# A change to a kernel

A Trainium2 kernel in raw Bass for eight cores. Each change is traced through the code before it is run; then its result is given, and at the end why.

## The inputs

From the reference program:

~~~python
D_MODEL = 2048
BATCH = 4
SEQ = 2048
DEPTH = 1
HEAD_DIM = 64
ATTN_SCALE = HEAD_DIM ** -0.5
SWA_Q_HEADS = 16
SWA_KV_HEADS = 2
SWA_WINDOW = 128
SWA_BLOCK = 128
MOBA_HEADS = 16
MOBA_BLOCK = 256
MOBA_TOPK = 3
MOBA_Q_CHUNK = 16
N_GROUPS = 4
EXPERTS_PER_GROUP = 4
N_EXPERTS = N_GROUPS * EXPERTS_PER_GROUP
D_EXPERT = 512
TOPK_IN_GROUP = 2
EPS = 1e-6
SWA_Q_DIM = SWA_Q_HEADS * HEAD_DIM
SWA_KV_DIM = SWA_KV_HEADS * HEAD_DIM
MOBA_DIM = MOBA_HEADS * HEAD_DIM
IN_COLS = SWA_Q_DIM + 2 * SWA_KV_DIM + 3 * MOBA_DIM + 2 * D_MODEL
kernel_name = "hybrid_swa_moba_hier_moe"
def setup_inputs(seed: int = 0) -> dict:
    key = jax.random.key(seed)
    ks = jax.random.split(key, 20)
    nrm = lambda k, shape, fan: jax.random.normal(k, shape, jnp.float32) * fan ** -0.5
    gain = lambda k, n: 1.0 + 0.1 * jax.random.normal(k, (n,), jnp.float32)
    return {
        "x": jax.random.normal(ks[0], (BATCH, SEQ, D_MODEL), jnp.float32),
        "g_mix": gain(ks[1], D_MODEL),
        "w_in": nrm(ks[2], (D_MODEL, IN_COLS), D_MODEL),
        "q_norm_swa": gain(ks[3], HEAD_DIM),
        "k_norm_swa": gain(ks[4], HEAD_DIM),
        "sinks": jax.random.normal(ks[5], (SWA_Q_HEADS,), jnp.float32),
        "q_norm_moba": gain(ks[6], HEAD_DIM),
        "k_norm_moba": gain(ks[7], HEAD_DIM),
        "w_up_swa": nrm(ks[8], (SWA_Q_DIM, D_MODEL), SWA_Q_DIM),
        "w_up_moba": nrm(ks[9], (MOBA_DIM, D_MODEL), MOBA_DIM),
        "w_out": nrm(ks[10], (D_MODEL, D_MODEL), D_MODEL),
        "g_ffn": gain(ks[11], D_MODEL),
        "w_router_group": nrm(ks[12], (D_MODEL, N_GROUPS), D_MODEL),
        "w_router_expert": nrm(ks[13], (N_GROUPS, D_MODEL, EXPERTS_PER_GROUP), D_MODEL),
        "w_gate_e": nrm(ks[14], (N_EXPERTS, D_MODEL, D_EXPERT), D_MODEL),
        "w_up_e": nrm(ks[15], (N_EXPERTS, D_MODEL, D_EXPERT), D_MODEL),
        "w_down_e": nrm(ks[16], (N_EXPERTS, D_EXPERT, D_MODEL), D_EXPERT),
    }
~~~

## The kernel

This version passes the check below. Parts that the changes do not touch are left out, as marked.

~~~python
import numpy as np
import ml_dtypes
from collections import Counter
from contextlib import ExitStack
import concourse.bass as bass
import concourse.mybir as mybir
from concourse.bass_utils import run_bass_kernel_spmd
F32 = mybir.dt.float32
BF16 = mybir.dt.bfloat16
U8 = mybir.dt.uint8
I32 = mybir.dt.int32
ALU = mybir.AluOpType
AF = mybir.ActivationFunctionType
AX = mybir.AxisListType
NPBF = ml_dtypes.bfloat16
D = 2048
NOWN = 1024
NKV = 2048
EPS = 1e-6
SCALE = 0.125
BIG = 32768.0
IN_COLS = 8448
# ... lines 23 to 29 stand in the diff
        self.passed = dict(passed or {})
    def wait_ge(self, sem, count):
        if count > self.passed.get(id(sem), 0):
            self.engine.wait_ge(sem, count)
            self.passed[id(sem)] = count
    def branch(self):
        return Waits(self.engine, self.passed)
def _split3(a):
    a = a.astype(np.float64)
    hi = a.astype(NPBF)
    r = a - hi.astype(np.float64)
    mid = r.astype(NPBF)
    r = r - mid.astype(np.float64)
    lo = r.astype(NPBF)
    return hi, mid, lo
def _const_tables():
    c = {}
    c["ident_bf"] = np.eye(128, dtype=np.float32).astype(NPBF)
    c["ident_f"] = np.eye(128, dtype=np.float32)
    bd = np.zeros((128, 128), np.float32)
    bd[:64, :64] = 1.0 / 64
    bd[64:, 64:] = 1.0 / 64
    c["bd64"] = bd.astype(NPBF)
    k = np.arange(128)[:, None].astype(np.float64)
    q = np.arange(128)[None, :].astype(np.float64)
    da = q - k
    da = np.where(da >= 0, da, 1e9)
    db = q + 128 - k
    db = np.where(db < 128, db, 1e9)
    c["dsw"] = np.concatenate([db, da], axis=1).astype(np.float32)
    c["mneg"] = np.where(q >= k, 0.0, -1e9).astype(NPBF)
    i = np.arange(NOWN)
    tq = (512 * (i // 256) + i % 256 - 768).astype(np.float64)
    tk = np.concatenate([tq - 256, tq])
    tabq = np.zeros((16, 6, NOWN), NPBF)
    tabk = np.zeros((16, 14, NKV), NPBF)
    ind = (np.arange(NKV)[None, :] // 256 == np.arange(8)[:, None]).astype(np.float32)
    for h in range(16):
        s = SLOPES[h]
        a = _split3(-s * tq / SCALE)
        b = _split3(s * tk / SCALE)
        for i in range(3):
            tabq[h, i] = a[i]
            tabq[h, 3 + i] = 1.0
            tabk[h, 8 + i] = 1.0
# ... lines 75 to 81 stand in the diff
def _percore_tables(hf):
    pb = np.full((128, 8, 8), -1e30, np.float32)
    for t in range(8):
        own = t // 2
        for n in range(8):
            if n == 4 + own:
                pb[:, t, n] = 1e30
            elif n < 4 and n <= own and (hf == 1 or n >= 1):
                pb[:, t, n] = 0.0
            elif 4 <= n < 4 + own:
                pb[:, t, n] = 0.0
    pv = np.full((128, 1), float(hf), np.float32)
# ... lines 94 to 98 left out
NR = 9
def attention_plan():
# ... lines 101 to 125 left out
    def load_wcols(c0):
        load = n["wload"]
        n["wload"] += 1
        put("load_w", load=load, slice=c0 // 128, jobs=slot_jobs[load % 4])
# ... lines 130 to 175 left out
    def fm_job(slot, half, lo, width, gain, outs, after=None):
        st = {}
        tiles = [1, 3, 5, 7] if half == "edge" else [(8 if half == "own" else 0) + t for t in range(lo // 128, (lo + width) // 128)]
        def step(k0):
            def fn():
                if k0 == 0:
                    st.update(new_job())
                slot_jobs[slot[0] % 4] = st["job"] + 1
                put("proj", k0=k0, job=st["job"], bank=st["bank"], free=st["free"], load=slot[0], half=half, lo=lo, width=width,
# ... lines 185 to 210 left out
    def finish_block(b, last_pv, branch, p, cols, parity, sink):
        def ln():
            put("den_ln", b=b, pv=last_pv, parity=parity, sink=sink)
        def mult():
            put("attn_out", b=b, branch=branch, p=p, cols=cols, parity=parity)
        ends.append((b, ln))
        ends.append((b, mult))
# ... lines 218 to 240 left out
    def swa_q_jobs(p):
        slot = []
        def ld():
            slot.append(load_wcols(C_QA + p * 128))
# ... lines 245 to 247 left out
        for h in range(2):
            jobs.append(fm_job(slot, "own", h * 512, 512, 0, [(("QS", p % 2, 0, h * 512), 0, 128)]))
# ... lines 250 to 279 left out
    def gate_steps(p):
        def g1():
            flush_to(pushed[0])
            put("gate", p=p, kmean=n["kmean"], hn=max(hn_of[("QA", 2 * (p % 2))], hn_of[("QA", 2 * (p % 2) + 1)]), free=bank2_free[0])
# ... lines 284 to 410 left out
    todo = [(pos, st) for pos, job in todo for st in flatten([job])]
# ... lines 412 to 458 left out
ROUTE_DGL, ROUTE_MASK, ROUTE_DSL, ROUTE_ALL = 4, 22, 26, 39
def output_plan():
# ... lines 461 to 469 left out
    def load_wo(slot):
        if wo_seq:
            cg = wo_seq.pop(0)
            n["load%d" % slot] += 1
            slot_of[cg] = slot
            put("load_wo", slot=slot, cg=cg, mm=n["mm"])
# ... lines 476 to 512 left out
    for pas, (t_lo, t_hi) in enumerate(((0, 4), (4, 6), (6, 8))):
        nb = 8 if pas == 0 else 4
        for ci in range(8):
            cg = (ci + (0, 5, 2)[pas]) % 8
            slot = slot_of[cg]
            for t in range(t_lo, t_hi):
# ... lines 519 to 521 left out
                put("wo", slot=slot, loads=n["load%d" % slot], t=t, cg=cg, bank=bank, no=no, free=free(bank))
# ... lines 523 to 528 left out
            if ci < 5:
                load_wo(slot)
# ... lines 531 to 549 left out
def routed_plan():
# ... lines 551 to 563 left out
    def gather(G):
        for k in range(16):
            b, free = pair()
            put("gather", G=G, k=k, bank=b, free=free)
            bank_free[b] = [("X_act" if k % 2 == 0 else "X_dve", 8 * G + k // 2 + 1)]
        b, free = pair()
        put("slot_w", G=G, bank=b, free=free)
        bank_free[b] = [("slot_w", G + 1)]
    def onehot_turn(G):
        b, free = pair()
        put("onehot_turn", G=G, bank=b, free=free)
        bank_free[b] = [("O_act", G + 1), ("O_dve", G + 1)]
# ... lines 576 to 583 left out
    def gateup(x):
        for fp in range(2):
            for u in range(2):
                for f in range(2):
                    i = n["slice"]
                    n["slice"] += 1
                    for lo in (0, 8):
                        put("gateup", x=x, fp=fp, u=u, f=f, lo=lo, slice=i, loaded=slice_loaded(i))
                        if combq:
                            combine(*combq.pop(0))
            put("hidden", x=x, fp=fp)
# ... lines 595 to 609 left out
    put("onehot", G=0)
# ... lines 611 to 613 left out
    for G in range(4):
        for e4 in range(4):
            x = G * 4 + e4
            gateup(x)
            assert not combq
            if e4 == 0 and G > 0:
                onehot_turn(G)
            if e4 == 2 and G < 3:
                put("onehot", G=G + 1)
            if e4 == 3 and G < 3:
                gather(G + 1)
            down(x)
    return plan, start
def build_program():
    nc = bass.Bass("TRN2", target_bir_lowering=False)
    es = ExitStack()
    def din(name, shape, dt):
        return nc.dram_tensor(name, list(shape), dt, kind="ExternalInput").ap()
    xs = din("xs", [NKV, D], F32)
    win_d = din("win", [66, 128, 2048], F32)
    wv_d = din("wv", [4, 128, 4096], F32)
    wup_d = din("wup", [16, 128, 2048], F32)
    wo_d = din("wo", [8, 128, 4096], F32)
    w_r = din("w_r", [D, 32], F32)
    wexp_d = din("wexp", [192, 128, 2048], F32)
# ... lines 639 to 645 stand in the diff
    sinks_bc = din("sinks_bc", [128, 16], F32)
    ident_bf_d = din("ident_bf", [128, 128], BF16)
    ident_f_d = din("ident_f", [128, 128], F32)
    bd64_d = din("bd64", [128, 128], BF16)
    dsw_d = din("dsw", [128, 256], F32)
    mneg_d = din("mneg", [128, 128], BF16)
    tabq_d = din("tabq", [16, 6, NOWN], BF16)
    tabk_d = din("tabk", [16, 14, NKV], BF16)
    pastbias_d = din("pastbias", [128, 64], F32)
    pvcol_d = din("pvcol", [128, 1], F32)
    y = nc.dram_tensor("y", [NOWN, D], F32, kind="ExternalOutput").ap()
    y_v = y.rearrange("(t p) d -> p t d", p=128)
    xs_own = xs[NOWN:NKV, :].rearrange("(t p) d -> p t d", p=128)
    arena = es.enter_context(nc.sbuf_tensor("arena", [128, ARENA], U8))
    psum = es.enter_context(nc.psum_tensor("psum", [128, 4096], F32))
    def PS(b, lo=0, hi=512):
        return psum[:, b * 512 + lo:b * 512 + hi]
    def PSB(b, lo=0, hi=1024):
        return psum[:, b * 512:(b + 1) * 512].bitcast(BF16)[:, lo:hi]
    class Region:
# ... lines 666 to 669 left out
        def alloc(self, shape, dt, at=None):
            nb = {F32: 4, BF16: 2, I32: 4}[dt]
            n = int(np.prod(shape[1:])) * nb
            n32 = (n + 31) // 32 * 32
            off = self.off if at is None else at
            assert off + n32 <= self.size, (off, n32, self.size)
            if at is None:
                self.off += n32
            v = arena[:, self.base + off:self.base + off + n].bitcast(dt)
            if len(shape) == 3:
                v = v.rearrange("p (a b) -> p a b", b=shape[2])
            return v
    CONST_SZ = 7680
    R1_SZ = 65536
    R2_SZ = 32768
    RC = Region(0, CONST_SZ)
    R1 = Region(CONST_SZ, R1_SZ)
    R2 = Region(CONST_SZ + R1_SZ, R2_SZ)
    R3 = Region(CONST_SZ + R1_SZ + R2_SZ, ARENA - CONST_SZ - R1_SZ - R2_SZ)
    ident_bf = RC.alloc([128, 128], BF16)
# ... lines 690 to 696 stand in the diff
    pvcol = RC.alloc([128, 1], F32)
    pastbias = RC.alloc([128, 64], F32)
    dsw = RC.alloc([128, 256], F32)
    Tsw = [RC.alloc([128, 256], F32) for _ in range(2)]
    mneg = RC.alloc([128, 128], BF16)
    ss1 = RC.alloc([128, 16], F32)
    ln1 = RC.alloc([128, 16], F32)
    rs1 = RC.alloc([128, 16], F32)
    const_loads = [(ident_bf, ident_bf_d), (ident_f, ident_f_d), (bd64, bd64_d), (gcols, gcols_d), (expsink, sinks_bc),
                   (pvcol, pvcol_d), (pastbias, pastbias_d), (dsw, dsw_d), (mneg, mneg_d), (ustrict, ustrict_d), (iota, iota_d)]
    ALL_CONST = 16 * len(const_loads)
    hTp = R1.alloc([128, 16, 1024], BF16)
# ... lines 709 to 738 left out
    xt = [R2.alloc([128, D], F32, at=i * 8192) for i in range(3)] + [R3.alloc([128, D], F32, at=off_KA + 4096)]
    gbc = R2.alloc([128, D], F32, at=3 * 8192)
    xn = [R3.alloc([128, D], BF16, at=off_KA - 8192 + i * 4096) for i in range(2)]
    junk = R3.alloc([128, D], BF16, at=off_KA)
    by_name = {"QA": QA, "KA": KA, "KS": KS, "QS": QS}
    gslot = [[R3.alloc([128, 16, 128], BF16, at=(i * 2 + j) * 4096) for j in range(2)] for i in range(2)]
    upair = [R3.alloc([128, 16, 128], BF16, at=16384 + i * 4096) for i in range(2)]
    uslot = [[upair[i][:, j * 8:j * 8 + 8, :] for j in range(2)] for i in range(2)]
    x1 = R1.alloc([128, 8, D], F32, at=0)
    R3.reset(24576)
    sga = [R3.alloc([128, 512], F32) for _ in range(2)]
    sgb = [R3.alloc([128, 512], F32) for _ in range(2)]
    tmul = [R3.alloc([128, 512], F32) for _ in range(2)]
    off_merged = R3.off
    mergedT = R3.alloc([128, 16, 1024], BF16)
    off_wo = R3.off
    woslot = [R3.alloc([128, 16, 256], BF16) for _ in range(2)]
    woslot.append(R3.alloc([128, 16, 256], BF16, at=16384))
    ring = [R3.alloc([128, 2048], BF16, at=i * 4096) for i in range(NR)]
    assert NR * 4096 <= off_merged
    R2.reset()
# ... lines 760 to 766 stand in the diff
    P = R3.alloc([128, 8, 256], BF16)
    hid = [R3.alloc([128, 4, 256], BF16) for _ in range(2)]
    off_hidend = R3.off
    R3.reset(off_wo + 2 * 8192)
    wr_sb = R3.alloc([128, 16, 32], F32)
    LT = [R3.alloc([128, 128], F32) for _ in range(2)]
    L_all = R3.alloc([128, 8, 32], F32)
    assert R3.off <= off_wo + 3 * 8192
    R3.reset(off_hidend)
    sg = [R3.alloc([128, 512], F32) for _ in range(2)]
    comb = R3.alloc([128, 8, 16], F32)
    Mb = R3.alloc([128, 8, 16], BF16)
    pos = R3.alloc([128, 8, 16], BF16)
# ... lines 780 to 788 left out
    rt_small = [R3.alloc([128, 8, 16], F32, at=off_hidend - 4096 + i * 512) for i in range(7)]
    assert R3.off <= R3.size, (R3.off, R3.size)
    gbc2 = R3.alloc([128, D], F32, at=7 * 4096)
    h2f = [h2[:, 4:6, :].rearrange("p a b -> p (a b)").bitcast(F32), R3.alloc([128, D], F32, at=0),
           R3.alloc([128, D], F32, at=off_X), R3.alloc([128, D], F32, at=off_X + 8192)]
    h2Tf = [h2[:, 6:8, :].rearrange("p a b -> p (a b)").bitcast(F32).rearrange("p (a b) -> p a b", b=128),
            R3.alloc([128, 16, 128], F32, at=8192), R3.alloc([128, 16, 128], F32, at=off_X + 16384),
            R3.alloc([128, 16, 128], F32, at=off_X + 24576)]
    h2T = R3.alloc([128, 16, 1024], BF16, at=off_X)
    hidT = R3.alloc([128, 4, 1024], BF16, at=off_Y)
# ... lines 799 to 802 left out
    sem = {}
# ... lines 804 to 814 left out
    signals("proj", "norm_square", "norm_sum", "norm_ln", "norm_exp", "norm_out", "kmean", "v_out", "sv_out")
    signals("sinks", "table", "score", "exp", "table_mult", "pv", "den_ln", "den_exp", "attn_out")
    signals("ones", "kmean_bf", "gate_mm", "gate_add", "gate_max", "sel", "sel_stage", "sel_turn", "sel_out")
    signals("gate_proj", "sigmoid", "gate_mult", "merged")
    signals("wo_mm", "x1_add", "h2_sum", "h2_ln", "h2_rs", "h2_scaled", "h2_turn", "h2T_act", "h2T_dve", "h2_bf",
            "router_mm", "router_copy", "router_turn", "logits")
    signals("route", "route_exp", "route_mm", "flag")
    signals("onehot", "gather_mm", "X_act", "X_dve", "slot_w_mm", "slot_w", "onehot_turn", "O_act", "O_dve", "slice_used", "silu", "hid",
            "Y_act", "Y_dve", "combine_mm", "y_add")
    signals("h2_all_turn", "h2_all", "dense_gate_mm", "dense_silu", "dense_hid", "dense_mm", "dense_add")
    def norm_dst(out, width):
        (name, i, row, col), lo, hi = out
        if name == "KS":
# ... lines 828 to 833 stand in the diff
            if kind == "x_turn":
                i = s["i"]
                w.wait_ge(sem["const_loaded"], ALL_CONST)
                w.wait_ge(sem["x_scaled"], i + 1)
                for k in range(16):
                    if k == 0:
                        w.wait_ge(sem["hT_lo"], i)
                    if k == 8:
                        w.wait_ge(sem["hT_hi"], i)
                    r = e.transpose(out=PSB(6 + k // 8, (k % 8) * 128, (k % 8 + 1) * 128), in_=xn[i % 2][:, k * 128:(k + 1) * 128],
                                    identity=ident_bf)
                    if k == 7:
                        r.then_inc(sem["x_turn_lo"], 1)
                r.then_inc(sem["x_turn_hi"], 1)
            elif kind == "proj":
                slot = s["load"] % 4
# ... lines 850 to 852 left out
                if s["k0"] == 0:
                    w.wait_ge(sem["w_loaded%d" % slot], 16 * (s["load"] // 4 + 1))
# ... lines 855 to 858 left out
                for k in range(s["k0"], s["k0"] + 4):
                    rhs = src[:, k] if s["half"] == "edge" else src[:, k, s["lo"]:s["lo"] + s["width"]]
                    r = e.matmul(PS(s["bank"], 0, s["width"]), lhsT=wslot[slot][:, k, :], rhs=rhs, start=(k == 0), stop=(k == 15))
# ... lines 862 to 876 left out
            elif kind == "sv_proj":
                t, slot = s["t"], s["load"] % 4
                src, tc = (hTp, t * 128) if t < 8 else (hTo, (t - 8) * 128)
                w.wait_ge(sem["w_loaded%d" % slot], 16 * (s["load"] // 4 + 1))
# ... lines 881 to 884 left out
                for k in range(16):
                    r = e.matmul(PS(s["bank"], s["j"] * 128, (s["j"] + 1) * 128), lhsT=src[:, k, tc:tc + 128], rhs=wslot[slot][:, k, :],
# ... lines 887 to 895 left out
            elif kind == "gate":
# ... lines 897 to 970 left out
    def tensor_gates(e, w):
        for it in range(32):
# ... lines 973 to 990 left out
            for bank, wt, at in ((bya, uslot[st][0], attn_swa), (byb, uslot[st][1], attn_moba)):
                for k in range(8):
                    r = e.matmul(PS(bank), lhsT=wt[:, k, :], rhs=at[:, k, tl:tl + 512], start=(k == 0), stop=(k == 7))
                r.then_inc(sem["gate_proj"], 1)
    def tensor_output(e, w):
        for s in out_plan:
            kind = s["kind"]
            if kind == "wo":
                slot, t, bank = s["slot"], s["t"], s["bank"]
                w.wait_ge(sem["wo_loaded%d" % slot], 16 * s["loads"])
# ... lines 1001 to 1004 left out
                for k in range(16):
                    r = e.matmul(PS(bank, 0, 256), lhsT=mergedT[:, k, t * 128:(t + 1) * 128], rhs=woslot[slot][:, k, :],
# ... lines 1007 to 1034 left out
        w.wait_ge(sem["route"], ROUTE_MASK)
        e.matmul(PS(0, 0, 128), lhsT=ustrict, rhs=Mb.rearrange("p t e -> p (t e)"), start=True, stop=False)
        e.matmul(PS(0, 0, 128).rearrange("p (g h e) -> p g h e", h=2, e=16)[:, :, 1, :], lhsT=onesb, rhs=Mv[:, :, 0, :],
                 start=False, stop=True)
        e.matmul(PS(1, 0, 128), lhsT=onesb, rhs=Mb.rearrange("p t e -> p (t e)"), start=True, stop=True).then_inc(sem["route_mm"], 1)
    def tensor_routed(e, w, part):
        for s in part:
            kind = s["kind"]
            if kind == "gather":
                G, k, b = s["G"], s["k"], s["bank"]
                w.wait_ge(sem["onehot"], G + 1)
                for name, count in s["free"]:
                    w.wait_ge(sem[name], count)
                if G == 0:
                    w.wait_ge(sem["h2_bf"], 8)
                for tg in range(4):
# ... lines 1051 to 1057 stand in the diff
                G, b = s["G"], s["bank"]
                w.wait_ge(sem["route"], ROUTE_ALL)
                for name, count in s["free"]:
                    w.wait_ge(sem[name], count)
                for tg in range(4):
                    for ep in range(2):
                        c0 = (tg * 2 + ep) * 6
                        for th in range(2):
                            t = tg * 2 + th
                            r = e.matmul(PS(b, c0, c0 + 6), lhsT=P[:, t, ep * 128:(ep + 1) * 128],
                                         rhs=wsp[:, t, (G * 4 + ep * 2) * 3:(G * 4 + ep * 2 + 2) * 3], start=(th == 0), stop=(th == 1))
                r.then_inc(sem["slot_w_mm"], 1)
            elif kind == "onehot_turn":
                for name, count in s["free"]:
                    w.wait_ge(sem[name], count)
                for ep in range(2):
                    for t in range(8):
                        r = e.transpose(out=PSB(s["bank"] + ep, t * 128, (t + 1) * 128), in_=P[:, t, ep * 128:(ep + 1) * 128],
                                        identity=ident_bf)
                    r.then_inc(sem["onehot_turn"], 1)
            elif kind == "gateup":
                x, fp, u, f, lo = s["x"], s["fp"], s["u"], s["f"], s["lo"]
                e4, bank, i = x % 4, s["fp"] * 2 + s["u"], s["slice"]
                if lo == 0:
                    w.wait_ge(sem[s["loaded"][0]], s["loaded"][1])
                    w.wait_ge(sem["silu"] if u == 0 else sem["hid"], 2 * (x - 1) + fp + 1)
                    w.wait_ge(sem["X_act"], 8 * (x // 4 + 1))
# ... lines 1085 to 1091 stand in the diff
            elif kind == "down":
                x, n, b, i = s["x"], s["n"], s["bank"], s["slice"]
                w.wait_ge(sem[s["loaded"][0]], s["loaded"][1])
                for name, count in s["free"]:
                    w.wait_ge(sem[name], count)
                Wv = ring[i % NR].rearrange("p (c d) -> p c d", d=512)
                for pr in range(2):
                    for fc in range(4):
                        w.wait_ge(sem["hid"], 2 * x + fc // 2 + 1)
                        r = e.matmul(PS(b + pr), lhsT=hid[x % 2][:, fc, pr * 128:(pr + 1) * 128], rhs=Wv[:, fc, :],
                                     start=(fc == 0), stop=(fc == 3))
                r.then_inc(sem["slice_used"], 1)
# ... lines 1104 to 1114 left out
    def tensor_dense(e, w):
        for t in range(8):
            for hh in range(2):
                w.wait_ge(sem["h2_all"], 2 * t + hh - 1)
                for k in range(8):
                    r = e.transpose(out=PSB(hh, k * 128, (k + 1) * 128), in_=h2[:, t, (hh * 8 + k) * 128:(hh * 8 + k + 1) * 128],
# ... lines 1121 to 1123 left out
        for x in range(16):
            for fp in range(2):
                base = x * 12 + fp * 4
                for f in range(2):
                    for n in range(2):
                        g = (x * 4 + fp * 2 + f) * 2 + n
                        for bank, i in ((n * 2, base + f), (n * 2 + 1, base + 2 + f)):
# ... lines 1131 to 1133 left out
                            Wv = ring[i % NR].rearrange("p (k f) -> p k f", f=128)
                            for k in range(16):
                                r = e.matmul(PS(bank), lhsT=Wv[:, k, :], rhs=h2T[:, k, n * 512:(n + 1) * 512], start=(k == 0), stop=(k == 15))
                            r.then_inc(sem["dense_gate_mm"], 1)
            for n in range(4):
# ... lines 1139 to 1142 left out
                Wv = ring[i % NR].rearrange("p (c d) -> p c d", d=512)
                for t in range(8):
                    m = (x * 4 + n) * 8 + t
                    w.wait_ge(sem["dense_add"], m - 3)
                    for fc in range(4):
                        r = e.matmul(PS(4 + m % 4), lhsT=hidT[:, fc, t * 128:(t + 1) * 128], rhs=Wv[:, fc, :], start=(fc == 0), stop=(fc == 3))
# ... lines 1149 to 1161 left out
    def scalar_attention(e, w):
        w.wait_ge(sem["init"], 1)
        for s in plan:
# ... lines 1165 to 1183 left out
                e.activation(out=sqb[i % 2][:, 0:width], in_=PS(s["bank"], 0, width), func=AF.Square).then_inc(sem["norm_square"], 1)
# ... lines 1185 to 1193 left out
            elif kind == "sv_out":
                w.wait_ge(sem["const_loaded"], ALL_CONST)
                w.wait_ge(sem["proj"], s["job"] + 1)
                for g in range(2):
                    for j, t in enumerate(s["tiles"]):
                        place = 3 * (t // 2) if t < 8 else 3 * ((t - 8) // 2) + 1 + t % 2
                        dst = VS[g][:, place, :].rearrange("p (a b) -> p a b", b=64)[:, 0:3:2, :]
                        src = PS(s["bank"], j * 128 + g * 64, j * 128 + g * 64 + 64).unsqueeze(1).to_broadcast([128, 2, 64])
# ... lines 1202 to 1250 left out
    def scalar_output(e, w):
        for s in out_plan:
            kind = s["kind"]
            if kind == "h2_norm":
# ... lines 1255 to 1260 left out
                e.activation(out=h2[:, t, :], in_=x1[:, t, :], func=AF.Square, accum_out=ss2[:, t:t + 1]).then_inc(sem["h2_sum"], 1)
# ... lines 1262 to 1265 left out
            elif kind == "h2_turn":
# ... lines 1267 to 1271 left out
                    e.activation(out=h2Tf[i][:, q4 * 4:(q4 + 1) * 4, :], in_=PS(bank).rearrange("p (a b) -> p a b", b=128),
                                 func=AF.Copy).then_inc(sem["h2T_act"], 1)
                if q4 == 3:
                    w.wait_ge(sem["h2_scaled"], t + 1)
                    e.activation(out=h2[:, t, :], in_=h2f[i], func=AF.Copy).then_inc(sem["h2_bf"], 1)
        w.wait_ge(sem["route"], ROUTE_DGL)
        e.activation(out=eg, in_=dgl, func=AF.Exp).then_inc(sem["route_exp"], 1)
        w.wait_ge(sem["route"], ROUTE_DSL)
        e.activation(out=ex, in_=dsl, func=AF.Exp).then_inc(sem["route_exp"], 1)
    def scalar_routed(e, w, part):
        for s in part:
            kind = s["kind"]
            if kind == "gather" and s["k"] % 2 == 0:
# ... lines 1285 to 1291 stand in the diff
                e.activation(out=O[:, 0, :], in_=PSB(s["bank"]), func=AF.Copy).then_inc(sem["O_act"], 1)
            elif kind == "hidden":
# ... lines 1294 to 1300 stand in the diff
                w.wait_ge(sem["slice_used"], s["slice"] + 1)
                w.wait_ge(sem["slot_w"], x // 4 + 1)
                w.wait_ge(sem["combine_mm"], s["combined"])
                for par in range(2):
                    r = e.activation(out=Y[ed * 64:ed * 64 + 64, par, n * 512:(n + 1) * 512], in_=PS(b)[par * 64:par * 64 + 64, :],
                                     func=AF.Copy, scale=wcur[par * 64:par * 64 + 64, e4, 0:1])
                r.then_inc(sem["Y_act"], 1)
    def scalar_dense(e, w):
        for g in range(128):
            n = g % 2
            w.wait_ge(sem["dense_gate_mm"], 2 * g + 1)
            w.wait_ge(sem["dense_hid"], g - 1)
            e.activation(out=sg[n], in_=PS(n * 2), func=AF.Silu).then_inc(sem["dense_silu"], 1)
# ... lines 1314 to 1325 left out
    def vector_attention(e, w):
        e.memset(epscol, EPS)
        e.memset(ss1, 0.0).then_inc(sem["init"], 1)
        for s in plan:
            kind = s["kind"]
            if kind == "x_norm":
# ... lines 1332 to 1335 left out
                e.scalar_tensor_tensor(out=xn[i % 2], in0=xt[sl], scalar=rs1[:, t:t + 1], op0=ALU.mult, in1=gbc,
                                       op1=ALU.mult).then_inc(sem["x_scaled"], 1)
# ... lines 1338 to 1343 left out
            elif kind == "ones":
# ... lines 1345 to 1351 left out
                for g in range(2):
                    e.tensor_scalar(out=VS[g][:, 0:1, 64:128], in0=VS[g][:, 0:1, 64:128], scalar1=pvcol[:, 0:1], scalar2=None, op0=ALU.mult)
                e.tensor_scalar(out=VA[0][:, 0:4, 64:128], in0=VA[0][:, 0:4, 64:128], scalar1=pvcol[:, 0:1], scalar2=None,
                                op0=ALU.mult).then_inc(sem["ones"], 1)
            elif kind == "ones_1":
# ... lines 1357 to 1360 left out
                e.tensor_scalar(out=VA[1][:, 0:4, 64:128], in0=VA[1][:, 0:4, 64:128], scalar1=pvcol[:, 0:1], scalar2=None, op0=ALU.mult)
            elif kind == "norm_scale":
# ... lines 1363 to 1366 left out
                for out in s["outs"]:
# ... lines 1368 to 1371 left out
                    r = e.scalar_tensor_tensor(out=dst, in0=mm, scalar=gcols[lo:hi, gain:gain + 1], op0=ALU.mult, in1=inv, op1=ALU.mult)
                r.then_inc(sem["norm_out"], 1)
                if s["kmean"] is not None:
                    buf, ci = s["kmean"]
                    w.wait_ge(sem["norm_out"], i + 1)
                    for q in range(2):
                        r = e.tensor_reduce(out=kmf[0:64, q * 8 + ci * 2:q * 8 + ci * 2 + 2],
                                            in_=KA[2 * buf + q][0:64, ci * 512:(ci + 1) * 512].rearrange("p (n l) -> p n l", l=256),
                                            axis=AX.X, op=ALU.add)
                    r.then_inc(sem["kmean"], 1)
            elif kind == "v_out":
# ... lines 1383 to 1387 left out
                if t0 == 0:
                    e.tensor_scalar(out=dst, in0=src, scalar1=pvcol[:, 0:1], scalar2=None, op0=ALU.mult).then_inc(sem["v_out"], 1)
                else:
                    e.tensor_copy(out=dst, in_=src).then_inc(sem["v_out"], 1)
            elif kind == "gate":
# ... lines 1393 to 1397 left out
                e.tensor_tensor(out=gm.rearrange("p (i a) b -> p i (a b)", i=2), in0=PS(2, 0, 128).rearrange("p (i a) -> p i a", i=2),
                                in1=pastbias.unsqueeze(1).to_broadcast([128, 2, 64]), op=ALU.add).then_inc(sem["gate_add"], 1)
# ... lines 1400 to 1404 left out
            elif kind == "sel_stage":
                p = s["p"]
                w.wait_ge(sem["gate_max"], 2 * p + 2)
                e.tensor_tensor(out=selt, in0=gm, in1=m8[:, :, 3:4].to_broadcast([128, 16, 8]), op=ALU.is_ge).then_inc(sem["sel"], 1)
                w.wait_ge(sem["sel"], p + 1)
                w.wait_ge(sem["sel_turn"], 2 * p)
                e.tensor_scalar(out=stage_t[:, :, 64:72], in0=selt, scalar1=BIG, scalar2=-BIG, op0=ALU.mult,
# ... lines 1412 to 1417 left out
            elif kind == "exp" and s["branch"] == "swa":
# ... lines 1419 to 1421 left out
                e.tensor_tensor(out=Pt[s["pi"]].rearrange("p (a b) -> p a b", b=256), in0=Sp[s["si"]].rearrange("p (a b) -> p a b", b=256),
                                in1=Tsw[h % 2].unsqueeze(1).to_broadcast([128, 2, 256]), op=ALU.mult).then_inc(sem["table_mult"], 1)
            elif kind == "attn_out":
# ... lines 1425 to 1427 left out
                w.wait_ge(sem["den_exp"], b + 1)
                e.tensor_tensor(out=dst[v0:v0 + 64, :], in0=PS(ob)[v0:v0 + 64, :], in1=Rt[r][v0:v0 + 64, :], op=ALU.mult).then_inc(sem["attn_out"], 1)
    def vector_gates(e, w):
        for it in range(32):
            c, n, alt = it // 2, it % 2, it % 2
            bya, byb = ((3, 4), (6, 7))[alt]
            w.wait_ge(sem["gate_proj"], 4 * it + 3)
            w.wait_ge(sem["sigmoid"], 2 * it + 1)
            e.tensor_tensor(out=tmul[alt], in0=PS(bya), in1=sga[alt], op=ALU.mult).then_inc(sem["gate_mult"], 1)
            w.wait_ge(sem["gate_proj"], 4 * it + 4)
            w.wait_ge(sem["sigmoid"], 2 * it + 2)
            e.tensor_tensor(out=sgb[alt], in0=PS(byb), in1=sgb[alt], op=ALU.mult).then_inc(sem["gate_mult"], 1)
            w.wait_ge(sem["gate_mult"], 2 * it + 2)
            e.tensor_tensor(out=mergedT[:, c, n * 512:(n + 1) * 512], in0=tmul[alt], in1=sgb[alt], op=ALU.add).then_inc(sem["merged"], 1)
    def vector_output(e, w):
        e.memset(ss2, 0.0)
        e.memset(onesb, 1.0).then_inc(sem["init"], 1)
        for s in out_plan:
            kind = s["kind"]
            if kind == "wo":
                t, cg = s["t"], s["cg"]
                w.wait_ge(sem["wo_mm"], s["no"] + 1)
                w.wait_ge(sem["x1_loaded%d" % max(0, t - 3)], 64 if t < 4 else 16)
                e.tensor_tensor(out=x1[:, t, cg * 256:(cg + 1) * 256], in0=PS(s["bank"], 0, 256), in1=x1[:, t, cg * 256:(cg + 1) * 256],
                                op=ALU.add).then_inc(sem["x1_add"], 1)
            elif kind == "h2_norm":
                t, i = s["t"], s["buf"]
                w.wait_ge(sem["gbc2_loaded"], 16)
                w.wait_ge(sem["x1_add"], s["adds"])
                w.wait_ge(sem["h2_rs"], t + 1)
                for name, count in s["h2f_free"]:
                    w.wait_ge(sem[name], count)
                e.scalar_tensor_tensor(out=h2f[i], in0=x1[:, t, :], scalar=rs2[:, t:t + 1], op0=ALU.mult, in1=gbc2,
                                       op1=ALU.mult).then_inc(sem["h2_scaled"], 1)
# ... lines 1462 to 1467 left out
                              in_=PS(s["bank"]).rearrange("p (a b) -> p a b", b=128)).then_inc(sem["h2T_dve"], 1)
# ... lines 1469 to 1472 left out
                e.tensor_copy(out=LT[t % 2][0:32, :], in_=PS(s["bank"], 0, 128)[0:32, :]).then_inc(sem["router_copy"], 1)
# ... lines 1474 to 1476 left out
                e.tensor_copy(out=L_all[:, t, :], in_=PS(s["bank"], 0, 32)).then_inc(sem["logits"], 1)
# ... lines 1478 to 1487 left out
    def vector_route_head(e, w):
        done = [0]
        def then(r):
            done[0] += 1
            r.then_inc(sem["route"], 1)
            w.wait_ge(sem["route"], done[0])
        def first_of(mask):
            then(e.tensor_tensor(out=wt, in0=mask, in1=desc, op=ALU.mult))
            then(e.tensor_reduce(out=tie, in_=wt, axis=AX.X, op=ALU.max))
            then(e.tensor_tensor(out=mask, in0=wt, in1=tie.to_broadcast([128, 8, 4]), op=ALU.is_equal))
# ... lines 1498 to 1501 left out
        then(e.tensor_reduce(out=mg, in_=lg, axis=AX.X, op=ALU.max))
        then(e.tensor_tensor(out=ohg, in0=lg, in1=mg.to_broadcast([128, 8, 4]), op=ALU.is_ge))
        then(e.tensor_tensor(out=dgl, in0=lg, in1=mg.to_broadcast([128, 8, 4]), op=ALU.subtract))
        assert done[0] == ROUTE_DGL
        first_of(ohg)
        then(e.tensor_tensor(out=tmp16.rearrange("p t (g e) -> p t g e", e=4), in0=le.rearrange("p t (g e) -> p t g e", e=4),
                             in1=ohg.unsqueeze(3).to_broadcast([128, 8, 4, 4]), op=ALU.mult))
        then(e.tensor_reduce(out=sl, in_=tmp16.rearrange("p t (g e) -> p t e g", e=4), axis=AX.X, op=ALU.add))
        then(e.tensor_reduce(out=l1, in_=sl, axis=AX.X, op=ALU.max))
        then(e.tensor_tensor(out=msk, in0=sl, in1=l1.to_broadcast([128, 8, 4]), op=ALU.is_ge))
        first_of(msk)
        then(e.scalar_tensor_tensor(out=sl2, in0=msk, scalar=-1e30, op0=ALU.mult, in1=sl, op1=ALU.add))
        then(e.tensor_reduce(out=l2, in_=sl2, axis=AX.X, op=ALU.max))
        then(e.tensor_tensor(out=msk2, in0=sl2, in1=l2.to_broadcast([128, 8, 4]), op=ALU.is_ge))
        first_of(msk2)
        then(e.tensor_tensor(out=msk, in0=msk, in1=msk2, op=ALU.add))
        then(e.tensor_tensor(out=Mb.rearrange("p t (g e) -> p t g e", e=4), in0=ohg.unsqueeze(3).to_broadcast([128, 8, 4, 4]),
                             in1=msk.unsqueeze(2).to_broadcast([128, 8, 4, 4]), op=ALU.mult))
        assert done[0] == ROUTE_MASK, done[0]
        w.wait_ge(sem["route_mm"], 1)
        then(e.tensor_reduce(out=flag_f.rearrange("p (g e) -> p g e", e=16), in_=PS(1, 0, 128).rearrange("p (g h e) -> p g e h", h=2, e=16),
                             axis=AX.X, op=ALU.add))
        then(e.tensor_reduce(out=flag_m, in_=flag_f, axis=AX.X, op=ALU.max))
        e.tensor_scalar(out=flag_i, in0=flag_m, scalar1=CAP + 0.5, scalar2=None, op0=ALU.is_gt).then_inc(sem["flag"], 1)
        then(e.scalar_tensor_tensor(out=pos.rearrange("p t e -> p (t e)"), in0=PS(0, 0, 128), scalar=1.0, op0=ALU.add,
                                    in1=Mb.rearrange("p t e -> p (t e)"), op1=ALU.mult))
        return done
    def vector_route_tail(e, w, done):
        def then(r):
            done[0] += 1
            r.then_inc(sem["route"], 1)
            w.wait_ge(sem["route"], done[0])
        then(e.tensor_tensor(out=dsl, in0=sl, in1=l1.to_broadcast([128, 8, 4]), op=ALU.subtract))
        assert done[0] == ROUTE_DSL, done[0]
        w.wait_ge(sem["route_exp"], 1)
        then(e.tensor_reduce(out=sumg, in_=eg, axis=AX.X, op=ALU.add))
        then(e.reciprocal(out=gp, in_=sumg))
        w.wait_ge(sem["route_exp"], 2)
        then(e.tensor_tensor(out=exm, in0=ex, in1=msk, op=ALU.mult))
        then(e.tensor_reduce(out=den, in_=exm, axis=AX.X, op=ALU.add))
        then(e.reciprocal(out=fac, in_=den))
        then(e.tensor_tensor(out=fac, in0=fac, in1=gp, op=ALU.mult))
        then(e.tensor_tensor(out=wexp, in0=exm, in1=fac.to_broadcast([128, 8, 4]), op=ALU.mult))
        then(e.tensor_tensor(out=comb.rearrange("p t (g e) -> p t g e", e=4), in0=ohg.unsqueeze(3).to_broadcast([128, 8, 4, 4]),
                             in1=wexp.unsqueeze(2).to_broadcast([128, 8, 4, 4]), op=ALU.mult))
        then(e.tensor_copy(out=wv3[:, :, :, 0], in_=comb))
        then(e.tensor_tensor(out=r1, in0=comb, in1=wv3[:, :, :, 0], op=ALU.subtract))
        then(e.tensor_copy(out=wv3[:, :, :, 1], in_=r1))
        then(e.tensor_tensor(out=r2, in0=r1, in1=wv3[:, :, :, 1], op=ALU.subtract))
        then(e.tensor_copy(out=wv3[:, :, :, 2], in_=r2))
        assert done[0] == ROUTE_ALL, done[0]
    def vector_routed(e, w, part, done=None):
        for s in part:
            kind = s["kind"]
# ... lines 1556 to 1571 stand in the diff
                w.wait_ge(sem["slot_w_mm"], G + 1)
                w.wait_ge(sem["Y_act"], 16 * (G - 1))
                for par in range(2):
                    for ed in range(2):
                        for pr in range(2):
                            r = e.tensor_reduce(out=wsl[G % 2].rearrange("p (c d) a -> p a d c", d=2)[par * 64:(par + 1) * 64, pr, ed, :],
                                                in_=pv[ed * 64:(ed + 1) * 64, pr, par, :, ed, :], axis=AX.X, op=ALU.add)
                r.then_inc(sem["slot_w"], 1)
            elif kind == "onehot_turn":
                w.wait_ge(sem["onehot_turn"], 2 * s["G"] + 2)
                e.tensor_copy(out=O[:, 1, :], in_=PSB(s["bank"] + 1)).then_inc(sem["O_dve"], 1)
            elif kind == "hidden":
# ... lines 1584 to 1591 stand in the diff
                w.wait_ge(sem["slice_used"], s["slice"] + 1)
                w.wait_ge(sem["slot_w"], x // 4 + 1)
                w.wait_ge(sem["combine_mm"], s["combined"])
                for par in range(2):
                    r = e.tensor_scalar(out=Y[ed * 64:ed * 64 + 64, 2 + par, n * 512:(n + 1) * 512], in0=PS(b + 1)[par * 64:par * 64 + 64, :],
                                        scalar1=wcur[par * 64:par * 64 + 64, e4, 1:2], scalar2=None, op0=ALU.mult)
                r.then_inc(sem["Y_dve"], 1)
            elif kind == "combine":
                n, tg, b = s["n"], s["tg"], s["bank"]
                w.wait_ge(sem["combine_mm"], s["no"] + 1)
                w.wait_ge(sem["x1_add"], 64)
                w.wait_ge(sem["y_add"], s["before"])
                e.tensor_tensor(out=x1[:, tg * 2:tg * 2 + 2, n * 512:(n + 1) * 512],
                                in0=psum[:, b * 512:(b + 2) * 512].rearrange("p (a c) -> p a c", c=512),
                                in1=x1[:, tg * 2:tg * 2 + 2, n * 512:(n + 1) * 512], op=ALU.add).then_inc(sem["y_add"], 1)
    def vector_dense(e, w):
# ... lines 1608 to 1613 left out
        for x in range(16):
            w.wait_ge(sem["dense_mm"], 32 * x)
            for gi in range(8):
# ... lines 1617 to 1619 left out
                e.tensor_tensor(out=hidT[:, gi // 2, n * 512:(n + 1) * 512], in0=PS(n * 2 + 1), in1=sg[n], op=ALU.mult).then_inc(sem["dense_hid"], 1)
            for n in range(4):
                for t in range(8):
# ... lines 1623 to 1625 left out
                    e.scalar_tensor_tensor(out=x1[:, t, n * 512:(n + 1) * 512], in0=PS(4 + m % 4), scalar=comb[:, t, x:x + 1], op0=ALU.mult,
# ... lines 1627 to 1713 left out
    def sync(e):
# ... lines 1715 to 1742 left out
        for s in out_plan:
            kind = s["kind"]
            if kind == "load_wo":
                slot, cg = s["slot"], s["cg"]
                w.wait_ge(sem["wo_converted%d" % (cg // 4)], 64)
                if slot == 2:
                    w.wait_ge(sem["gate_proj"], 128)
                w.wait_ge(sem["wo_mm"], s["mm"])
                e.dma_start(out=woslot[slot].rearrange("p a b -> p (a b)"), in_=wobf_d[cg]).then_inc(sem["wo_loaded%d" % slot], 16)
# ... lines 1752 to 1791 left out
def _col_slices(w, n):
    return np.ascontiguousarray(w.reshape(16, 128, -1, n).transpose(2, 1, 0, 3).reshape(-1, 128, 16 * n))
def _expert_slices(wg, wu, wd):
# ... lines 1795 to 1797 left out
    w = np.concatenate([g[:, 0:2], u[:, 0:2], g[:, 2:4], u[:, 2:4], d], axis=1)
    return np.ascontiguousarray(w.reshape(192, 128, 2048))
def _prepare_inputs(inputs, cores):
# ... lines 1801 to 1804 left out
    f = lambda a: np.ascontiguousarray(np.asarray(a, dtype=np.float32))
    x = f(inputs["x"])
    shared = {
        "win": _col_slices(f(inputs["w_in"]), 128), "wv": _col_slices(f(inputs["w_in"])[:, C_VB:C_VB + 1024], 256),
        "wup": _col_slices(np.concatenate([f(inputs["w_up_swa"]), f(inputs["w_up_moba"])], axis=0), 128),
        "wo": _col_slices(f(inputs["w_out"]), 256),
        "w_r": np.ascontiguousarray(np.concatenate(
            [f(inputs["w_router_group"]), f(inputs["w_router_expert"]).transpose(1, 0, 2).reshape(D, 16),
             np.zeros((D, 12), np.float32)], axis=1)),
        "wexp": _expert_slices(f(inputs["w_gate_e"]), f(inputs["w_up_e"]), f(inputs["w_down_e"])),
        "ustrict": c["ustrict"], "iota": c["iota"],
        "gmix_bc": np.ascontiguousarray(np.broadcast_to(f(inputs["g_mix"])[None, :], (128, D))),
        "gffn_bc": np.ascontiguousarray(np.broadcast_to(f(inputs["g_ffn"])[None, :], (128, D))),
        "gcols": np.ascontiguousarray(np.stack(
            [np.tile(f(inputs[k]), 2) for k in ("q_norm_swa", "k_norm_swa", "q_norm_moba", "k_norm_moba")], axis=1)),
        "sinks_bc": np.ascontiguousarray(np.broadcast_to(f(inputs["sinks"])[None, :], (128, 16))),
# ... lines 1821 to 1824 left out
    for cid in cores:
# ... lines 1826 to 1829 left out
        m["xs"] = np.ascontiguousarray(xs_)
# ... lines 1831 to 1834 left out
def kernel(**inputs):
# ... lines 1836 to 1841 left out
    out = np.empty((4, 2048, D), np.float32)
# ... lines 1843 to 1846 left out
~~~

## The check

Each version is built for the chip and then run in the instruction-level simulator with its race detector on. The run must end, and the outputs must be finite and agree with the reference within bounds. A version can fail by a data race, a semaphore race, a deadlock, NaN or inf, wrong values, a read of memory that it has not written, or a refusal by the build. The simulator fills memory that was never written with NaN and refuses most reads of bytes that still belong to an earlier tile. The race detector takes semaphore waits and drains, with what follows from them, as order. Queue order serves between TensorE's matmuls and transposes, except in the row-tile case below; on another engine it does not order a compute instruction's write after an earlier compute instruction's read, whatever the distance. It also counts as data races, when nothing orders them, two engines on one PSUM bank and 32-partition quadrant, reads included; two matmuls from different row tiles of one tiling mode into one bank and quadrant; and two Pool instructions in which different Q7 cores both read or both write the same 16 partitions, the cores being counted from each operand's start partition. A wait on an engine's compute instruction covers its earlier compute instructions. Most reads of SBUF or PSUM bytes last written under another tensor's name are refused, padding included.

## Change 1, to the kernel above

~~~diff
--- before.py
+++ after.py
@@ -23,7 +23,7 @@
 C_QA, C_KA, C_VA, C_QB, C_KB, C_VB, C_GA, C_GB = 0, 1024, 1152, 1280, 2304, 3328, 4352, 6400
 SLOPES = [2.0 ** (-(h + 1) / 2.0) for h in range(16)]
 ARENA = 211968
-CAP = 64
+SLOTS, CAP = 64, 56
 class Waits:
     def __init__(self, engine, passed=None):
         self.engine = engine
@@ -75,7 +75,8 @@
             tabk[h, 11 + i] = b[i]
         tabk[h, 0:8] = ind.astype(NPBF)
     c["ustrict"] = np.triu(np.ones((128, 128), np.float32), 1).astype(NPBF)
-    c["iota"] = np.broadcast_to(np.arange(1, CAP + 1, dtype=np.float32), (128, CAP)).astype(NPBF)
+    slot = np.arange(1, SLOTS + 1, dtype=np.float32)
+    c["iota"] = np.broadcast_to(np.where(slot <= CAP, slot, -1.0), (128, SLOTS)).astype(NPBF)
     c["tabq"] = tabq
     c["tabk"] = tabk
     return c
@@ -639,7 +640,7 @@
     wbf_d = nc.dram_tensor("wbf", [NCONV, 128, 2048], BF16).ap()
     wobf_d = nc.dram_tensor("wobf", [8, 128, 4096], BF16).ap()
     ustrict_d = din("ustrict", [128, 128], BF16)
-    iota_d = din("iota", [128, CAP], BF16)
+    iota_d = din("iota", [128, SLOTS], BF16)
     gmix_bc = din("gmix_bc", [128, D], F32)
     gffn_bc = din("gffn_bc", [128, D], F32)
     gcols_d = din("gcols", [128, 4], F32)
@@ -690,7 +691,7 @@
     ident_f = RC.alloc([128, 128], F32)
     bd64 = RC.alloc([128, 128], BF16)
     ustrict = RC.alloc([128, 128], BF16)
-    iota = RC.alloc([128, CAP], BF16)
+    iota = RC.alloc([128, SLOTS], BF16)
     gcols = RC.alloc([128, 4], F32)
     epscol = RC.alloc([128, 1], F32)
     expsink = RC.alloc([128, 16], F32)
@@ -760,7 +761,7 @@
     h2 = R2.alloc([128, 8, D], BF16)
     off_X = off_merged
     off_Y = off_X + 32768
-    X = R3.alloc([128, 16, 1024], BF16, at=off_X)
+    X = R3.alloc([128, 16, 16 * CAP], BF16, at=off_X)
     R3.reset(off_Y)
     Y = R3.alloc([128, 4, D], BF16)
     O = R3.alloc([128, 2, 1024], BF16)
@@ -828,6 +829,10 @@
             dst = KS[i][row:row + hi - lo, :].rearrange("p (c x) -> p c x", x=384)
             return dst[:, :, 0:128] if col < 0 else dst[:, col:col + 2, 128:384]
         return by_name[name][i][row:row + hi - lo, col:col + width]
+    def gathered(b):
+        return psum[:, b * 512:(b + 2) * 512].rearrange("p (t c) -> p t c", c=256)[:, :, 0:4 * CAP].rearrange("p t (e s) -> p e t s", s=CAP)
+    def live(v):
+        return v.rearrange("p (f c) -> p f c", c=256)[:, :, 0:4 * CAP]
     def tensor_attention(e, w):
         for s in plan:
             kind = s["kind"]
@@ -1051,7 +1056,8 @@
                     bank, c0 = b + tg // 2, (tg % 2) * 256
                     for th in range(2):
                         t = tg * 2 + th
-                        r = e.matmul(PS(bank, c0, c0 + 256), lhsT=h2[:, t, k * 128:(k + 1) * 128], rhs=P[:, t, :],
+                        r = e.matmul(PS(bank, c0, c0 + 4 * CAP), lhsT=h2[:, t, k * 128:(k + 1) * 128],
+                                     rhs=P[:, t, :].rearrange("p (e s) -> p e s", s=SLOTS)[:, :, 0:CAP],
                                      start=(th == 0), stop=(th == 1))
                 r.then_inc(sem["gather_mm"], 1)
             elif kind == "slot_w":
@@ -1085,7 +1091,7 @@
                     w.wait_ge(sem["X_dve"], 8 * (x // 4 + 1))
                 Wv = ring[i % NR].rearrange("p (k f) -> p k f", f=128)
                 for k in range(lo, lo + 8):
-                    r = e.matmul(PS(bank, f * 256, f * 256 + 256), lhsT=Wv[:, k, :], rhs=X[:, k, e4 * 256:(e4 + 1) * 256],
+                    r = e.matmul(PS(bank, f * 256, f * 256 + 4 * CAP), lhsT=Wv[:, k, :], rhs=X[:, k, e4 * 4 * CAP:(e4 + 1) * 4 * CAP],
                                  start=(k == 0), stop=(k == 15))
                 if lo == 8:
                     r.then_inc(sem["slice_used"], 1)
@@ -1285,7 +1291,7 @@
                 k, b = s["k"], s["bank"]
                 w.wait_ge(sem["gather_mm"], 16 * s["G"] + k + 1)
                 e.activation(out=X[:, k, :].rearrange("p (e t s) -> p e t s", e=4, s=CAP),
-                             in_=psum[:, b * 512:(b + 2) * 512].rearrange("p (t e s) -> p e t s", e=4, s=CAP),
+                             in_=gathered(b),
                              func=AF.Copy).then_inc(sem["X_act"], 1)
             elif kind == "onehot_turn":
                 w.wait_ge(sem["onehot_turn"], 2 * s["G"] + 1)
@@ -1294,7 +1300,7 @@
                 x, fp = s["x"], s["fp"]
                 w.wait_ge(sem["slice_used"], 12 * x + 4 * fp + 2)
                 w.wait_ge(sem["hid"], 2 * (x - 1) + fp + 1)
-                e.activation(out=sg[fp], in_=PS(fp * 2), func=AF.Silu).then_inc(sem["silu"], 1)
+                e.activation(out=live(sg[fp]), in_=live(PS(fp * 2)), func=AF.Silu).then_inc(sem["silu"], 1)
             elif kind == "down":
                 x, n, b = s["x"], s["n"], s["bank"]
                 e4, ed, wcur = x % 4, x % 2, wsl[(x // 4) % 2]
@@ -1556,16 +1562,19 @@
             if kind == "onehot":
                 G = s["G"]
                 w.wait_ge(sem["onehot_turn"], 2 * G)
-                e.tensor_tensor(out=P.rearrange("p t (e s) -> p t e s", s=CAP),
-                                in0=pos[:, :, G * 4:G * 4 + 4].unsqueeze(3).to_broadcast([128, 8, 4, CAP]),
-                                in1=iota.unsqueeze(1).unsqueeze(1).to_broadcast([128, 8, 4, CAP]), op=ALU.is_equal).then_inc(sem["onehot"], 1)
+                e.tensor_tensor(out=P.rearrange("p t (e s) -> p t e s", s=SLOTS),
+                                in0=pos[:, :, G * 4:G * 4 + 4].unsqueeze(3).to_broadcast([128, 8, 4, SLOTS]),
+                                in1=iota.unsqueeze(1).unsqueeze(1).to_broadcast([128, 8, 4, SLOTS]), op=ALU.is_equal).then_inc(sem["onehot"], 1)
                 if G == 0:
                     vector_route_tail(e, w, done)
+                    w.wait_ge(sem["route"], ROUTE_ALL)
+                    for h in hid:
+                        e.memset(h.rearrange("p f (t s) -> p f t s", s=SLOTS)[:, :, :, CAP:SLOTS], 0.0)
             elif kind == "gather" and s["k"] % 2 == 1:
                 k, b = s["k"], s["bank"]
                 w.wait_ge(sem["gather_mm"], 16 * s["G"] + k + 1)
                 e.tensor_copy(out=X[:, k, :].rearrange("p (e t s) -> p e t s", e=4, s=CAP),
-                              in_=psum[:, b * 512:(b + 2) * 512].rearrange("p (t e s) -> p e t s", e=4, s=CAP)).then_inc(sem["X_dve"], 1)
+                              in_=gathered(b)).then_inc(sem["X_dve"], 1)
             elif kind == "slot_w":
                 G = s["G"]
                 pv = PS(s["bank"], 0, 48).rearrange("p (a q c d j) -> p a q c d j", a=2, q=2, c=2, d=2)
@@ -1584,8 +1593,11 @@
                 x, fp = s["x"], s["fp"]
                 w.wait_ge(sem["slice_used"], 12 * x + 4 * fp + 4)
                 w.wait_ge(sem["silu"], 2 * x + fp + 1)
-                e.tensor_tensor(out=hid[x % 2][:, fp * 2:fp * 2 + 2, :].rearrange("p a b -> p (a b)"), in0=PS(fp * 2 + 1), in1=sg[fp],
-                                op=ALU.mult).then_inc(sem["hid"], 1)
+                for f in range(2):
+                    up, gate = PS(fp * 2 + 1, f * 256, f * 256 + 4 * CAP), sg[fp][:, f * 256:f * 256 + 4 * CAP]
+                    r = e.tensor_tensor(out=hid[x % 2][:, fp * 2 + f, :].rearrange("p (t s) -> p t s", s=SLOTS)[:, :, 0:CAP],
+                                        in0=up.rearrange("p (t s) -> p t s", s=CAP), in1=gate.rearrange("p (t s) -> p t s", s=CAP), op=ALU.mult)
+                r.then_inc(sem["hid"], 1)
             elif kind == "down":
                 x, n, b = s["x"], s["n"], s["bank"]
                 e4, ed, wcur = x % 4, x % 2, wsl[(x // 4) % 2]
~~~

### Trace

1. Hunks in order.
 - `SLOTS, CAP = 64, 56` replaces `CAP = 64`.
 - The iota table holds 1..56, then -1 eight times, still 64 wide. Its DRAM and SBUF shapes stay `[128, 64]`.
 - `X` shrinks from `[128,16,1024]` to `[128,16,896]` at `off_X`.
 - New views are `gathered(b)`, over two banks, and `live(v)`, over 512 columns.
 - Gather matmuls write 224 columns, with rhs as 4 runs of 56.
 - Gateup writes 224 columns per `f` and reads X at a pitch of 224.
 - The ScalarE gather copy and the Silu use the new views.
 - VectorE: onehot uses SLOTS, and a memset of the `hid` pads is added after the route tail. The gather copy changes view. The hidden product becomes two instructions, and `hid` is incremented on the second.

2. One-hot. `pos` is (prefix + 1) * mask, so it is 0 or at least 1. Can a 0 match an iota entry? Entries are 1..56 and -1, so neither 0 nor any positive rank matches slots 56..63, and those columns of P are zero. P is still `[128,8,256]`, with 4 * 64 = 256. Values 1..56 and -1 are exact in bf16.

3. A rank above 56 drops out of P. Is a token then lost? `flag_i` uses `CAP + 0.5`, now 56.5. It is computed from counts summed over the two tiles of each `tg`, the same 256-token unit that `pos` ranks. A count of 57 therefore sets the flag, which serves the dense path. The branch lines are left out. With 256 tokens and 2 of 16 experts the mean is 32 and the deviation about 5.3, so 57 is rare, and dense code exists for it.

4. Gather. For k=0, tg=0: bank b, c0=0, columns 0..223. For tg=1: columns 256..479. For tg=2 and 3: bank b+1, likewise. Each pair th=0,1 is complete before the next `start` in that bank. A later start clears bits, not data, over the 2 KiB bank, as the Trainium skill's PSUM page states, so the finished 224 columns stand. The rhs is `[128,4,56]` with step 64 and the output is 2D with 224 columns. Is a 3D moving operand beside a 2D output accepted? The passing proj matmul has `rhs = src[:, k] if half == "edge"` with output `PS(s["bank"], 0, s["width"])`. The tiles 1,3,5,7 are not contiguous, so that rhs evidently has an extra dim too, although the defining lines are left out. Element count 4*56 = 224 agrees.

5. `gathered(b)`: 1024 columns become t=4 by 256, cut to 224, then split e=4, s=56 and permuted to e,t,s. Offset for t=3, e=3, s=55 is 768+168+55 = 991, inside a written range (768..991). No dead column 224..255 is read. The output `X[:, k, :]` is 896 = 4*4*56, laid out e,t,s. Both sides are partition plus three dims, as before. ScalarE takes even k, VectorE odd k; the `gather_mm` waits are unchanged.

6. Gateup. For e4=0 it reads X columns 0..223; for e4=1, 224..447; for e4=3, 672..895, the end of X. This matches the e-major pitch of 4*56. Output for f=0 is columns 0..223 and for f=1 columns 256..479 of `bank`. f=0 finishes at k=15 before f=1 starts. X overwrite by gather G+1: the copies wait on `gather_mm`, whose matmul follows the gateup reads in TensorE's order, and matmuls complete in program order.

7. Silu. `live` gives `[128,2,224]` on both sides, reading bank columns 0..223 and 256..479, all written. `sg` columns 224..255 and 480..511 stay unwritten on this path. Does any routed line read them? The product slices `sg[fp][:, f*256:f*256+224]`, so none does. The old waits on `hid` and `slice_used` remain.

8. Hidden product. For x=0, fp=0, f=0: PSUM 0..223 as `[4,56]`, sg likewise, output `hid[0][:,0,:]` at t*64+0..55. f=1 uses row 1. Only one input is in PSUM, which is the VectorE limit. The output is bf16 in SBUF. The single increment keeps the count at 2 per x; does it vouch for f=0? A wait on a compute instruction covers the engine's earlier compute instructions, so yes. For x=2 reuse of `hid[0]`, `slice_used >= 12*2+4*fp+4` lies after x=0's down matmuls on TensorE. For x=15 the same form holds.

9. `hid` pads. Down takes `lhsT=hid[x % 2][:, fc, pr*128:(pr+1)*128]`, so it reads pads. They are written by the new memset of both buffers: `[128,4,4,8]`, columns 56..63 of each 64. No product write touches them, and later `hid` increments cover the memset. So they are initialised zeros under the same arena tensor's name.

10. Does the memset hit live data? `rt_small` starts at `off_hidend - 4096`, exactly over the two 2048-byte `hid` buffers. Seven slots take 3584 bytes. The memset therefore must follow every routing use. On VectorE each tail op goes through `then`, which waits on its own `route` count; `r2` is copied out before ROUTE_ALL=39, and the added wait repeats 39. ScalarE's two Exps were awaited by `route_exp` 1 and 2. The names placed in `rt_small` are in left-out lines, so a flag word there cannot be excluded by name. Pads cover only bytes 112..127 of each 128, though, so a value at the start of a slot is untouched. `wsp`, `comb`, `pos` and `Mb` live elsewhere or have their own allocs where printed.

11. Slots 56..63 downstream. Their `hid` is 0, so down rows are 0; `wsl` from P's zero columns is 0; Y gets 0*0. O, the transpose of P, has zero rows there. Combine adds zero; its matmul lines are left out, but Y and O keep their 64-slot shapes.

12. Neighbours of the memset. It precedes gather copies on VectorE that write X, disjoint bytes. On the dense path, `hidT` occupies 8192 bytes at `off_Y`, inside Y, well below `hid`. X shrinking leaves `h2T` at `off_X` unaffected; no space grows.

13. Weighing. No definite fault was found. The riskiest access is down's read of `hid` pads over former routing scratch, closed by the route tail's own waits before the memset and by the later `hid` increment. Residual risk is in unseen names in `rt_small` and in a core tipping to the dense path. The forecast is a pass.

Verdict before the run: it passes the check (chance of passing: 88 in 100).

### Result

The version passed the check. It also gave the right result on a Trainium2 chip.

## Why change 1 passed

A near version produced NaN or inf:

~~~text
NonfiniteError: arena has 2 nan elements, 0.01220703125%
~~~

From that version to this one:

~~~diff
--- before.py
+++ after.py
@@ -1447,6 +1447,4 @@
             e.tensor_tensor(out=mergedT[:, c, n * 512:(n + 1) * 512], in0=tmul[alt], in1=sgb[alt], op=ALU.add).then_inc(sem["merged"], 1)
     def vector_output(e, w):
-        for h in hid:
-            e.memset(h.rearrange("p f (t s) -> p f t s", s=SLOTS)[:, :, :, CAP:SLOTS], 0.0)
         e.memset(ss2, 0.0)
         e.memset(onesb, 1.0).then_inc(sem["init"], 1)
@@ -1570,4 +1568,7 @@
                 if G == 0:
                     vector_route_tail(e, w, done)
+                    w.wait_ge(sem["route"], ROUTE_ALL)
+                    for h in hid:
+                        e.memset(h.rearrange("p f (t s) -> p f t s", s=SLOTS)[:, :, :, CAP:SLOTS], 0.0)
             elif kind == "gather" and s["k"] % 2 == 1:
                 k, b = s["k"], s["bank"]
~~~

The place most easily broken is the pads, columns 56..63 of each 64 in `hid`. The product now writes only `[:, :, 0:CAP]`, yet down still loads `hid[x % 2][:, fc, pr * 128:(pr + 1) * 128]`, pads included, so something must leave them finite.

`rt_small` is allocated at `off_hidend - 4096`, the start of the two 2048-byte `hid` buffers, and fills 3584 of those 4096 bytes with fp32 routing scratch. The memset is right because it stands after `vector_route_tail(e, w, done)`, whose every operation goes through `then` and waits on `route` up to 39. The added `w.wait_ge(sem["route"], ROUTE_ALL)` repeats a count already passed.

The near version cleared the pads at the head of `vector_output`, before routing. Routing then wrote fp32 words over them through `rt_small`, the only printed tenant of those bytes (the lines that name its slots are left out), and some 16-bit halves read as bf16 are NaN. Its message gives 2 NaN elements as 0.01220703125%, which is 2 of 16384 = 128 × 128, the size of one down `lhsT`; that this is the operand is likely, since the message names only `arena`. A zero `wsl` would not hide it, because 0 times NaN is NaN.

The rule, from the code's allocations, is that a clear of aliased bytes must follow their previous tenant's last use, reads included.

The trace in hindsight. The forecast was right. Step 10 decided it: it put `rt_small` over `hid` and concluded that the memset "must follow every routing use"; step 9 supplied the down read of the pads. The near version's NaN bears out step 10 and agrees with step 9, though the message does not name the operand. 

Step 4 took the shape of the "edge" operand from left-out lines, and step 10 left open a flag word in `rt_small`; the pass closes both for this run, since the build accepted the operand and the result was right. Step 3's branch to the dense path also stands in left-out lines, and whether any core took that path is not shown.

To carry over. When a change stops writing part of a buffer that is still read whole, find which earlier tenants share those bytes through `at=` offsets, and check that the padding is cleared after the last of their reads and writes and before the buffer's own first read.
